# A change to a kernel

A Trainium2 kernel in raw Bass. Each change is traced through the code before it is run; then its result is given, and at the end why.

## The inputs

From the reference program:

~~~python
D_MODEL = 1024
BATCH = 1
SEQ = 512
DEPTH = 1
HEAD_DIM = 64
N_HEADS_SB = 8
N_HEADS_FOX = 8
D_SB = N_HEADS_SB * HEAD_DIM
D_FOX = N_HEADS_FOX * HEAD_DIM
D_FF = 2816
CONV_WIDTH = 3
Q_BLOCK = 128
LN_EPS = 1e-5
DEEPNORM_ALPHA = (2.0 * DEPTH) ** 0.25
DEEPNORM_BETA = (8.0 * DEPTH) ** -0.25
FORGET_BIAS_MEAN = 3.0
SPLIT_SIZES = (D_SB, D_SB, D_SB, D_FOX, D_FOX, D_FOX, N_HEADS_FOX, D_MODEL, D_MODEL)
SPLIT_POINTS = tuple(int(v) for v in np.cumsum(SPLIT_SIZES)[:-1])
N_IN = int(sum(SPLIT_SIZES))
kernel_name = 'hybrid_stickbreak_fox_convglu_deepnorm'
_drawn_inputs = setup_inputs
def setup_inputs(seed: int = 0) -> dict:
    key = jax.random.key(seed)
    ks = jax.random.split(key, 16)
    f32 = jnp.float32
    x = jax.random.normal(ks[0], (BATCH, SEQ, D_MODEL), f32)
    col_scale = np.ones((N_IN,), np.float32)
    bounds = (0,) + SPLIT_POINTS + (N_IN,)
    for idx in (2, 5):
        col_scale[bounds[idx]:bounds[idx + 1]] = DEEPNORM_BETA
    bias_offset = np.zeros((N_IN,), np.float32)
    bias_offset[bounds[6]:bounds[7]] = FORGET_BIAS_MEAN
    w_in = jax.random.normal(ks[1], (DEPTH, D_MODEL, N_IN), f32) * D_MODEL ** -0.5 * jnp.asarray(col_scale)
    b_in = 0.02 * jax.random.normal(ks[2], (DEPTH, N_IN), f32) + jnp.asarray(bias_offset)
    w_proj_sb = jax.random.normal(ks[3], (DEPTH, D_SB, D_MODEL), f32) * D_SB ** -0.5 * DEEPNORM_BETA
    w_proj_fox = jax.random.normal(ks[4], (DEPTH, D_FOX, D_MODEL), f32) * D_FOX ** -0.5 * DEEPNORM_BETA
    w_out = jax.random.normal(ks[5], (DEPTH, D_MODEL, D_MODEL), f32) * D_MODEL ** -0.5 * DEEPNORM_BETA
    ln1_g = 1.0 + 0.02 * jax.random.normal(ks[6], (DEPTH, D_MODEL), f32)
    ln1_b = 0.02 * jax.random.normal(ks[7], (DEPTH, D_MODEL), f32)
    w_up = jax.random.normal(ks[8], (DEPTH, D_MODEL, 2 * D_FF), f32) * D_MODEL ** -0.5
    w_conv = jax.random.normal(ks[9], (DEPTH, CONV_WIDTH, D_FF), f32) * CONV_WIDTH ** -0.5
    b_conv = 0.02 * jax.random.normal(ks[10], (DEPTH, D_FF), f32)
    w_down = jax.random.normal(ks[11], (DEPTH, D_FF, D_MODEL), f32) * D_FF ** -0.5 * DEEPNORM_BETA
    ln2_g = 1.0 + 0.02 * jax.random.normal(ks[12], (DEPTH, D_MODEL), f32)
    ln2_b = 0.02 * jax.random.normal(ks[13], (DEPTH, D_MODEL), f32)
    return {'x': x, 'w_in': w_in, 'b_in': b_in, 'w_proj_sb': w_proj_sb,
            'w_proj_fox': w_proj_fox, 'w_out': w_out, 'ln1_g': ln1_g, 'ln1_b': ln1_b,
            'w_up': w_up, 'w_conv': w_conv, 'b_conv': b_conv, 'w_down': w_down,
            'ln2_g': ln2_g, 'ln2_b': ln2_b}
def setup_inputs(seed=0):
    import zlib
    import numpy as np
    out = dict(_drawn_inputs(seed))
    spreads = {}
    factors = {'ln1_b': 2.741, 'b_conv': 8.0, 'ln2_g': 2.892, 'ln2_b': 2.747}
    for name, (base, spread) in spreads.items():
        noise = np.random.default_rng([zlib.crc32(name.encode()), seed]).standard_normal(out[name].shape)
        drawn = base * np.exp(spread * noise) if base else spread * noise
        out[name] = __import__('jax').numpy.asarray(drawn.astype(out[name].dtype))
    for name, factor in factors.items():
        out[name] = (out[name] * factor).astype(out[name].dtype)
    return out
~~~

## The kernel

This version passes the check below. Parts that the changes do not touch are left out, as marked.

~~~python
import concourse.bass as bass
from concourse import mybir
from contextlib import ExitStack
P = 128
D_MODEL = 1024
SEQ = 512
HEAD_DIM = 64
D_SB = 512
D_FOX = 512
N_FORGET = 8
D_FF = 2816
CONV_WIDTH = 3
LN_EPS = 1e-5
ALPHA = 2.0 ** 0.25
KB = D_MODEL // P
SB = SEQ // P
FB = D_FF // P
PAIRS = D_SB // P
HALVES = 2 * PAIRS
NG = 2 * KB
BIG = 1e30
N_F = KB
N_QK0 = N_F + 1
N_PAIR = N_QK0 + 4
# ... lines 25 to 37 left out
FILLS = fills_of_halves()
FIRST = [N_PAIR + sum(map(len, FILLS[:h])) for h in range(HALVES + 1)]
TAIL = HALVES - 1
def shares_of(h):
    if h == 0:
        return 10, 6, 4, 4
    return (4, 12, 4, 4) if len(FILLS[h]) == 3 or h == TAIL else (4, 12, 8, 8)
def banks_of_halves():
    start, fill_banks, mixed_banks = 6, [], []
    for h in range(HALVES):
        n = 3 if h == TAIL else len(FILLS[h])
        fill_banks.append([start if k % 2 == 0 else 13 - start for k in range(n)])
        last = fill_banks[-1][-1]
        mixed_banks.append((last, 13 - last))
        start = 13 - last
    fill_banks[TAIL].append(3)
    return fill_banks, mixed_banks
FILL_BANKS, MIXED_BANKS = banks_of_halves()
QK_BLOCK = {(h // 2 + 1, index): FIRST[h] + k for h in range(HALVES) for k, (kind, index) in enumerate(FILLS[h])
            if kind == "qk"}
N_MERGE = FIRST[HALVES]
N_UP = N_MERGE + KB
N_DOWN = N_UP + 2 * FB
N_BLOCKS = N_DOWN + FB
W_SLOTS = 4
RESIDENT = 5
COL_QK = 0
COL_G = COL_QK + 4 * PAIRS
COL_F = COL_G + NG
COL_CW = COL_F + 1
COL_CB = COL_CW + CONV_WIDTH * FB
COL_SEL = COL_CB + FB
COL_MASK = COL_SEL + 6
N_COLS = COL_MASK + N_FORGET
KEY_OFF = [0, 640, 1024, 512]
QUERY_OFF = [896, 1024, 512, 0]
FLAT = 1280
MASKED = [(384, 1), (768, 2), (1152, 1)]
def layer(nc, xT, x_tok, w_stream, w_out, cols, rows, square, out):
    f32, f32r, bf16 = mybir.dt.float32, mybir.dt.float32r, mybir.dt.bfloat16
    ACT, ALU, AX = mybir.ActivationFunctionType, mybir.AluOpType, mybir.AxisListType
    ds = bass.ds
    K = 1024
# ... lines 81 to 84 left out
    def at(name, shape, dt, offset):
        return nc.alloc_sbuf_tensor_at(name, shape, dt, offset=offset)
# ... lines 87 to 94 left out
    r_lo = at("r_lo", [P, RESIDENT, 1024], f32r, area_o)
    r_hi = at("r_hi", [P, RESIDENT, 1024], f32r, area_a + 44 * K)
    a_hi = at("a_hi", [P, W_SLOTS + 1, SEQ], f32r, area_x)
    a_lo = at("a_lo", [P, W_SLOTS + 1, SEQ], f32r, area_x + 10 * K)
# ... lines 99 to 112 left out
    x1 = at("x1", [P, SB, D_MODEL], f32, area_g)
    ln_rows = at("ln_rows", [P, 4, D_MODEL], f32, area_g + 16 * K)
# ... lines 115 to 144 left out
    ident = at("ident", [P, P], f32, area_c + 2048 + 576)
    ident_bf = at("ident_bf", [P, P], bf16, area_c + 2624 + 1536)
    mask_bf = at("mask_bf", [P, 2, 2, P], bf16, area_c + 2624 + 1792)
    small = area_c + 2624 + 2816
    q_bias = at("q_bias", [P, 4 * PAIRS], f32, small)
    fx_nmax = at("fx_nmax", [P, SB], f32, small + 64)
    fx_sum = at("fx_sum", [P, SB], f32, small + 96)
    fx_rec = at("fx_rec", [P, SB], f32, small + 128)
    bn_parts = at("bn_parts", [P, 2, 6], f32, small + 160)
    bn_mv = at("bn_mv", [P, 2], f32, small + 224)
    ln_var = at("ln_var", [P, 1], f32, small + 256)
    ln_eps = at("ln_eps", [P, 1], f32, small + 416)
    ln_log = at("ln_log", [P, 1], f32, small + 288)
    ln_r0 = at("ln_r0", [P, 1], f32, small + 320)
    ln_nt = at("ln_nt", [P, 1], f32, small + 352)
    ln_r = at("ln_r", [P, 1], f32, small + 384)
    assert COL_MASK + N_FORGET == N_COLS and 4 * N_COLS <= 576
    def plain(ap):
        return ap.bitcast(f32)
    with ExitStack() as ctx:
        ps = ctx.enter_context(nc.psum_tensor("ps", [P, 8 * 512], f32))
        def bank(i):
            return ps[:, 512 * i:512 * (i + 1)]
        SB_PS, FX_PS = 0, 3 * 512
        def sem(name):
            return ctx.enter_context(nc.semaphore(name))
# ... lines 171 to 178 left out
        stored = sem("stored")
# ... lines 180 to 207 left out
        out_done = sem("out_done")
        ln_added, ln_stated, ln_aggred, ln_vared = sem("ln_added"), sem("ln_stated"), sem("ln_aggred"), sem("ln_vared")
        ln_logged, ln_rooted, ln_newton, ln_halved, ln_scale = (sem("ln_logged"), sem("ln_rooted"), sem("ln_newton"),
                                                                sem("ln_halved"), sem("ln_scale"))
        ln_gained, ln_done = sem("ln_gained"), sem("ln_done")
        x1_turned, x1_hi_done, x1_split = sem("x1_turned"), sem("x1_hi_done"), sem("x1_split")
        cv_biased, cv_one, cv_done, gelu_done = sem("cv_biased"), sem("cv_one"), sem("cv_done"), sem("gelu_done")
        act_ready, a_hi_done, a_split = sem("act_ready"), sem("a_hi_done"), sem("a_split")
        STACK = 4 * 16
        N_RESIDENT = N_BLOCKS - RESIDENT
        FREE_MERGE = 4
        FREE_ACT = 2
        block = ctx.enter_context(nc.Block())
        def rows_of(e):
            return slice(HEAD_DIM * e, HEAD_DIM * (e + 1))
        def other_rows(e):
            return rows_of(1 - e)
        def v_of_pair(pair, b):
            return v_all[:, :, ds(pair * P + D_SB * b, P)].rearrange("p s (e d) -> p s e d", e=2)
        def a_slot(f):
            return f % W_SLOTS if f < FB - 1 else W_SLOTS
        @block.sync
        def _(sp):
            def load(n, slot):
                sp.dma_start(w_raw[:, slot, :], w_stream[ds(n, 1), :, :].rearrange("o p c -> p (o c)")
                             if not isinstance(n, int) else w_stream[n, :, :]).then_inc(raw_in[slot], 16)
            def load_x(k):
                sp.dma_start(xT_raw[:, k, :], xT[k, :, :]).then_inc(x_in[k], 16)
# ... lines 236 to 247 left out
            def load_row(r):
                sp.dma_start(ln_rows[:, r, :], rows[1 + r, :].partition_broadcast(P)).then_inc(row_in[r], 16)
            def load_when_free(n):
                sp.wait_ge(block_done, n - (W_SLOTS - 1))
                load(n, n % W_SLOTS)
            def stack(b):
                for e in range(2):
                    own, other = rows_of(e), other_rows(e)
                    q, k = (sb_q[e], sb_k[e]) if b == 0 else (fx_q[e], fx_k[e])
                    k_other = qk_lo[own, 1, :] if b == 0 else k_bias_rows[own, e, :]
                    sp.dma_start(plain(q[other, :]), plain(q[own, :])).then_inc(stack_in[b], 16)
                    sp.dma_start(plain(k[other, :]), plain(k_other)).then_inc(stack_in[b], 16)
# ... lines 260 to 283 left out
            for s in range(SB):
                load_when_free(N_UP + s)
                sp.wait_ge(merged, FREE_MERGE + 2 * s + 2)
                sp.dma_start(x1[:, s, :], x_tok[P * s:P * (s + 1), :]).then_inc(tok_in[s], 16)
                if s < 2:
                    load_row(s)
# ... lines 290 to 296 left out
            for r in range(2, 4):
                load_row(r)
            sp.wait_ge(block_done, N_DOWN)
            for k in range(RESIDENT):
                sp.dma_start(r_raw[:, k, :], w_stream[N_RESIDENT + k, :, :]).then_inc(last_in[k], 16)
            n_loop = (N_RESIDENT - N_DOWN - 4) // 4
            with sp.Fori(0, n_loop) as i:
                for j in range(4):
                    sp.wait_ge(block_done, 4 * i + (N_DOWN + 1 + j))
                    load(4 * i + (N_DOWN + 4 + j), (N_DOWN + j) % 4)
            for n in range(N_DOWN + 4 + 4 * n_loop, N_RESIDENT):
                load_when_free(n)
            for s in range(SB):
                for half_ in range(2):
                    cs = slice(512 * half_, 512 * (half_ + 1))
                    sp.wait_ge(ln_done, 2 * (SB + s) + half_ + 1)
                    sp.dma_start(out[P * s:P * (s + 1), cs], x1[:, s, cs]).then_inc(stored, 16)
            sp.wait_ge(stored, 16 * 2 * SB)
        @block.gpsimd
        def _(pool):
            def low(n, slot):
                pool.wait_ge(hi_ready, n + 1)
                for half_ in range(2):
                    cs = slice(512 * half_, 512 * (half_ + 1))
                    lo = nc.gpsimd.tensor_tensor(w_lo[:, slot, cs], w_raw[:, slot, cs], plain(w_hi[:, slot, cs]),
                                                 ALU.subtract)
                lo.then_inc(lo_ready, 1)
            def v_low(pair):
                for b in range(2):
                    pool.wait_ge(v_hi_done, pair * 2 + (b + 1))
                    nc.gpsimd.tensor_tensor(v_parts[:, b, :, :, 1, :], v_of_pair(pair, b),
                                            plain(v_parts[:, b, :, :, 0, :]), ALU.subtract).then_inc(v_split, 1)
            assert (N_PAIR + 3) % 4 == 0
            with pool.Fori(0, (N_PAIR + 3) // 4) as i:
                for j in range(4):
                    low(4 * i + j, j)
            pool.wait_ge(v_ready, 2 * SB)
            for h in range(HALVES):
                if h % 2 == 0:
                    v_low(h // 2)
                for n in range(FIRST[h] + 3, FIRST[h + 1] + 3):
                    if n <= N_MERGE:
                        low(n, n % 4)
            with pool.Fori(0, 2) as i:
                for j in range(4):
                    d = 4 * i + j
                    low(4 * i + (N_MERGE + 1 + j), (N_MERGE + 1 + j) % 4)
                    pool.wait_ge(wout_hi_done, d + 1)
                    row_block = (slice(None), ds(d, 1))
                    nc.gpsimd.tensor_tensor(wout_lo[row_block].rearrange("p o c -> p (o c)"),
                                            wout_raw[row_block].rearrange("p o c -> p (o c)"),
                                            plain(wout_hi[row_block].rearrange("p o c -> p (o c)")),
                                            ALU.subtract).then_inc(wout_split, 1)
            n_loop = (N_RESIDENT - N_UP - 1) // 4
            with pool.Fori(0, n_loop) as i:
                for j in range(4):
                    low(4 * i + (N_UP + 1 + j), (N_UP + 1 + j) % 4)
            for n in range(N_UP + 1 + 4 * n_loop, N_RESIDENT):
                low(n, n % 4)
            for k in range(RESIDENT):
                pool.wait_ge(hi_ready, N_RESIDENT + k + 1)
                nc.gpsimd.tensor_tensor(r_lo[:, k, :], r_raw[:, k, :], plain(r_hi[:, k, :]),
                                        ALU.subtract).then_inc(lo_ready, 1)
        @block.scalar
        def _(act):
            def table(index):
                act.add_instruction(mybir.InstLoadActFuncSet(
                    name=nc.get_next_instruction_name(), act_func_set_id=index,
                    engine=mybir.EngineType.Activation))
            def arrived(n, slot, turn):
                act.wait_ge(raw_in[slot], turn * 16 + 16)
            def high(n, slot, turn, used):
                arrived(n, slot, turn)
                if used is not None:
                    act.wait_ge(block_done, used)
                nc.scalar.activation(w_hi[:, slot, :], w_raw[:, slot, :], ACT.Copy).then_inc(hi_ready, 1)
            def high_in_order(n):
                high(n, n % 4, n // 4, n - 3 if n >= 4 else None)
# ... lines 375 to 395 left out
            def read_qk(pair, j, bank_, done, free):
                act.wait_ge(block_done, done)
                if free is not None:
                    act.wait_ge(qk_split, free)
                bias = (q_bias if j % 2 == 0 else col)[:, ds(pair * 4 + j, 1)]
                nc.scalar.activation(qk_t[:, j % 2, :], bank(bank_), ACT.Identity, bias=bias,
                                     scale=HEAD_DIM ** -0.5 if j % 2 == 0 else 1.0).then_inc(block_read, 1)
# ... lines 403 to 406 left out
            def read_fill(h, k):
                kind, index = FILLS[h][k]
                if kind == "gate":
                    act.wait_ge(block_done, FIRST[h] + k + 1)
                    nc.scalar.activation(g_all[:, index, :], bank(FILL_BANKS[h][k]), ACT.Identity,
                                         bias=col[:, COL_G + index:COL_G + index + 1]).then_inc(block_read, 1)
                else:
                    pair = h // 2 + 1
                    read_qk(pair, index, FILL_BANKS[h][k], FIRST[h] + k + 1, pair * 4 + (index - 1))
            def fill(h, k):
                if k < len(FILLS[h]):
                    read_fill(h, k)
                    high_in_order(FIRST[h] + k + 3)
# ... lines 420 to 471 left out
            def merged_high(d):
                act.wait_ge(mg_sum, d + 1)
                nc.scalar.activation(mT_hi[:, d, :], bank(MERGE_BANKS[d % 4] + 1), ACT.Copy).then_inc(mg_hi, 1)
# ... lines 475 to 484 left out
            def root(k):
                act.wait_ge(ln_aggred, k + 1)
                nc.scalar.activation(ln_log[:], bn_mv[:, 1:2], ACT.Ln, bias=ln_eps[:]).then_inc(ln_logged, 1)
                act.wait_ge(ln_logged, k + 1)
                nc.scalar.activation(ln_r0[:], ln_log[:], ACT.Exp, scale=-0.5).then_inc(ln_rooted, 1)
            table(SET_LN_EXP)
            def x1_high(s):
                for half_ in range(2):
                    act.wait_ge(x1_turned, 2 * s + half_ + 1)
                    nc.scalar.activation(x1T_hi[:, 4 * half_:4 * half_ + 4, P * s:P * (s + 1)],
                                         bank(2 * s + half_).rearrange("p (k c) -> p k c", c=P),
                                         ACT.Copy).then_inc(x1_hi_done, 1)
            for s in range(SB):
                if s > 0:
# ... lines 499 to 502 left out
            def a_high(f, slot):
                act.wait_ge(act_ready, f + (FREE_ACT + 1))
                if not isinstance(f, int) or W_SLOTS <= f < FB - 1:
                    act.wait_ge(block_done, f + (N_DOWN - W_SLOTS + 1))
                nc.scalar.activation(a_hi[:, slot, :], aT[:, ds(f, 1), :].rearrange("p o c -> p (o c)"),
                                     ACT.Copy).then_inc(a_hi_done, 1)
            def up_pair(i):
                for j in range(2):
# ... lines 511 to 536 left out
                    high(None, m % 4, i + m // 4, 4 * i + (m - 3))
            assert N_DOWN + 4 * n_loop + 5 == N_RESIDENT
            for k in range(RESIDENT):
                act.wait_ge(last_in[k], 16)
                nc.scalar.activation(r_hi[:, k, :], r_raw[:, k, :], ACT.Copy).then_inc(hi_ready, 1)
            for f in range(4 + 4 * n_loop, FB):
                a_high(f, a_slot(f))
            for s in range(SB):
                root(SB + s)
        @block.vector
        def _(dve):
            def split_lo(out_lo, whole, part_hi):
                return nc.vector.tensor_tensor(out_lo, whole, plain(part_hi), ALU.subtract)
            for k in range(KB):
                dve.wait_ge(xhi_ready, k + 1)
                split_lo(xT_lo[:, k, :], xT_raw[:, k, :], xT_hi[:, k, :]).then_inc(xlo_ready, 1)
            dve.wait_ge(const_in, 48)
            nc.vector.tensor_scalar(q_bias[:], col[:, COL_QK:COL_QK + 4 * PAIRS], HEAD_DIM ** -0.5, None,
                                    ALU.mult)
            nc.vector.tensor_copy(ident_bf[:], sq_raw[:, 0, :])
            for side in range(2):
                nc.vector.tensor_copy(mask_bf[:, :, side, :], sq_raw[:, 1:3, :])
            nc.vector.memset(ln_eps[:], LN_EPS)
            nc.vector.memset(f_zero[:], 0.0).then_inc(const_ready, 1)
            dve.wait_ge(vb_in, 16)
            for i, b in enumerate(V_READ):
                s, br = b // 2, b % 2
                if i < 2 * SB - 1:
                    dve.wait_ge(v_summed, i + 1)
                else:
                    dve.wait_ge(block_done, KB)
                nc.vector.tensor_tensor(v_all[:, s, 512 * br:512 * (br + 1)], bank(b),
                                        vb_row[:, 512 * br:512 * (br + 1)], ALU.add).then_inc(v_ready, 1)
            dve.wait_ge(block_done, N_F + 1)
            dve.wait_ge(f_absed, 1)
# ... lines 572 to 576 left out
            dve.wait_ge(f_logged, 1)
            nc.vector.tensor_tensor_scan(f_cum[:], f_log[:], f_zero[:], 0.0, ALU.add, ALU.add).then_inc(f_cumed, 1)
            dve.wait_ge(f_cumed, 1)
            nc.vector.tensor_copy(f_hi[:], f_cum[:]).then_inc(f_split, 1)
# ... lines 581 to 583 left out
            def forget_rows(k, c0, sides):
                nc.vector.tensor_scalar(f_tmp[:], plain(f_lo[:]), col[:, c0 + 1:c0 + 2], col[:, c0 + 2:c0 + 3],
                                        ALU.mult, ALU.add).then_inc(f_part, 1)
                dve.wait_ge(f_part, k + 1)
                for side, r in sides:
                    nc.vector.scalar_tensor_tensor(side, plain(f_hi[r, :]), col[r, c0:c0 + 1], f_tmp[r, :],
                                                   ALU.mult, ALU.add).then_inc(f_ready, 1)
            def select_bias(h, e):
                other = other_rows(e)
                nc.vector.tensor_scalar(q_bias_rows[other, e, :], f_lhs[other, :], col[other, ds(COL_MASK + h, 1)],
                                        None, ALU.mult).then_inc(sel_ready, 1)
            def split_qk(j, m, read):
                dve.wait_ge(block_read, read)
# ... lines 597 to 616 left out
            def split_next(h, j):
                pair = h // 2 + 1
                if h % 2 == 0 or pair == PAIRS:
                    return
                if j < 2:
                    dve.wait_ge(sb_scored, h + 1)
                else:
                    dve.wait_ge(fx_scored, h + 1)
                split_qk(j, pair * 4 + j, QK_BLOCK[pair, j] - N_QK0 + 1)
            def fx_max(h):
                dve.wait_ge(fx_scored, h + 1)
                if h > 0:
                    dve.wait_ge(fx_exped, h * SB)
                for r in range(SB):
                    off, width = QUERY_OFF[r], P * (r + 1)
                    nc.vector.tensor_reduce(fx_nmax[:, r:r + 1], ps[:, FX_PS + off:FX_PS + off + width], AX.X,
                                            ALU.max, negate=True).then_inc(fx_maxed, 1)
            def sb_sums(h):
                dve.wait_ge(sb_relued, h + 1)
                dve.wait_ge(sb_lned, h + 1)
                for r in range(SB):
                    keys = slice(QUERY_OFF[r], QUERY_OFF[r] + P * (r + 1))
                    nc.vector.tensor_tensor_scan(sb_t[:, keys][:, ::-1], sb_t[:, keys][:, ::-1], sb_r[:, keys][:, ::-1],
                                                 0.0, ALU.add, ALU.add).then_inc(sb_summed, 1)
            def half(h):
# ... lines 642 to 653 left out
                for r in range(SB):
                    off, width = QUERY_OFF[r], P * (r + 1)
                    nc.vector.tensor_scalar(fx_p[:, off:off + width], fx_p[:, off:off + width],
                                            fx_rec[:, r:r + 1], None, ALU.mult).then_inc(fx_normed, 1)
                dve.wait_ge(sb_summed, (h + 1) * SB)
                nc.vector.tensor_tensor(sb_t[:], ps[:, SB_PS:SB_PS + FLAT], sb_t[:],
# ... lines 660 to 671 left out
                for b in (1, 0):
# ... lines 673 to 675 left out
                    nc.vector.tensor_tensor(o_sum[b][rows_, :], ps[0:HEAD_DIM, place:place + 512],
                                            o_low[b][rows_, :], ALU.add).then_inc(o_added[b], 1)
                    dve.wait_ge(o_added[b], h + 1)
                    nc.vector.tensor_copy(o_hi, o_sum[b][rows_, :]).then_inc(o_hi_done[b], 1)
# ... lines 680 to 684 left out
            with dve.Fori(0, 2) as i:
                for j in range(4):
# ... lines 687 to 691 left out
                    nc.vector.tensor_tensor(mg_t[:, 0, :], a_bank, g_all[:, ds(d, 1), :].rearrange("p o c -> p (o c)"),
                                            ALU.mult).then_inc(mg_a, 1)
                    nc.vector.tensor_tensor(b_bank, b_bank, g_all[:, ds(d + KB, 1), :].rearrange("p o c -> p (o c)"),
                                            ALU.mult).then_inc(mg_b, 1)
                    dve.wait_ge(mg_a, d + 1)
                    dve.wait_ge(mg_b, d + 1)
                    nc.vector.tensor_tensor(b_bank, b_bank, mg_t[:, 0, :], ALU.add).then_inc(mg_sum, 1)
                    dve.wait_ge(mg_hi, d + 1)
                    split_lo(mT_lo[:, ds(d, 1), :].rearrange("p o c -> p (o c)"), b_bank,
                             mT_hi[:, ds(d, 1), :].rearrange("p o c -> p (o c)")).then_inc(merged, 1)
            def half_of(s, half_):
                return x1[:, s, 512 * half_:512 * (half_ + 1)]
            def ln_add(s, k, half_, bank_):
                part = half_of(s, half_)
                dve.wait_ge(out_done, 2 * k + half_ + 1)
                nc.vector.scalar_tensor_tensor(part, part, ALPHA, bank(bank_), ALU.mult,
                                               ALU.add).then_inc(ln_added, 1)
                dve.wait_ge(ln_added, 2 * k + half_ + 1)
                nc.vector.bn_stats(bn_parts[:, half_, :], part).then_inc(ln_stated, 1)
            def ln_norm(s, k, gain):
                dve.wait_ge(ln_stated, 2 * k + 2)
                nc.vector.bn_aggr(bn_mv[:], bn_parts[:].rearrange("p a b -> p (a b)")).then_inc(ln_aggred, 1)
                dve.wait_ge(ln_aggred, k + 1)
                nc.vector.tensor_scalar(ln_var[:], bn_mv[:, 1:2], LN_EPS, None, ALU.add).then_inc(ln_vared, 1)
                if s == 0:
                    dve.wait_ge(row_in[gain], 16)
                nc.vector.scalar_tensor_tensor(x1[:, s, :], x1[:, s, :], bn_mv[:, 0:1], ln_rows[:, gain, :],
                                               ALU.subtract, ALU.mult).then_inc(ln_gained, 1)
                dve.wait_ge(ln_vared, k + 1)
                dve.wait_ge(ln_rooted, k + 1)
                nc.vector.scalar_tensor_tensor(ln_nt[:], ln_r0[:], ln_r0[:], ln_var[:], ALU.mult,
                                               ALU.mult).then_inc(ln_newton, 1)
                dve.wait_ge(ln_newton, k + 1)
                nc.vector.tensor_scalar(ln_nt[:], ln_nt[:], -0.5, 1.5, ALU.mult, ALU.add).then_inc(ln_halved, 1)
                dve.wait_ge(ln_halved, k + 1)
                nc.vector.tensor_tensor(ln_r[:], ln_nt[:], ln_r0[:], ALU.mult).then_inc(ln_scale, 1)
                dve.wait_ge(ln_scale, k + 1)
                dve.wait_ge(ln_gained, k + 1)
                if s == 0:
                    dve.wait_ge(row_in[gain + 1], 16)
                for half_ in range(2):
                    part = half_of(s, half_)
                    nc.vector.scalar_tensor_tensor(part, part, ln_r[:],
                                                   ln_rows[:, gain + 1, 512 * half_:512 * (half_ + 1)],
                                                   ALU.mult, ALU.add).then_inc(ln_done, 1)
            def x1_low(s):
                for half_ in range(2):
                    dve.wait_ge(x1_hi_done, 2 * s + half_ + 1)
                    where = (slice(None), slice(4 * half_, 4 * half_ + 4), slice(P * s, P * (s + 1)))
                    split_lo(x1T_lo[where], bank(2 * s + half_).rearrange("p (k c) -> p k c", c=P),
                             x1T_hi[where]).then_inc(x1_split, 1)
            for s in range(SB):
                dve.wait_ge(tok_in[s], 16)
                ln_add(s, s, 0, 2 * s)
                if s > 0:
# ... lines 747 to 752 left out
            def up_pair(i):
                for j in range(2):
                    f = 2 * i + j
                    for t, (before, after) in ((1, (cv_biased, cv_one)), (2, (cv_one, cv_done))):
                        dve.wait_ge(before, f + 1)
                        nc.vector.scalar_tensor_tensor(
                            conv[:, j, t:SEQ], ps[:, 512 * 2 * j:512 * (2 * j + 1) - t],
                            col[:, ds(f * CONV_WIDTH + (COL_CW + CONV_WIDTH - 1 - t), 1)], conv[:, j, t:SEQ],
                            ALU.mult, ALU.add).then_inc(after, 1)
                    dve.wait_ge(gelu_done, f + 1)
                    dve.wait_ge(block_done, 4 * i + (N_UP + 2 * j + 2))
                    nc.vector.tensor_tensor(aT[:, ds(f, 1), :].rearrange("p o c -> p (o c)"), bank(2 * j + 1),
                                            gelu[:, j, :], ALU.mult).then_inc(act_ready, 1)
            def a_low(f, slot):
                dve.wait_ge(a_hi_done, f + 1)
                split_lo(a_lo[:, slot, :], aT[:, ds(f, 1), :].rearrange("p o c -> p (o c)"),
                         a_hi[:, slot, :]).then_inc(a_split, 1)
            with dve.Fori(0, FB // 2 - 1) as i:
                up_pair(i)
            a_low(0, 0)
            a_low(1, 1)
            up_pair(FB // 2 - 1)
            n_loop = (FB - 3) // 4
            with dve.Fori(0, n_loop) as i:
                for j in range(4):
                    a_low(4 * i + (j + 2), (j + 2) % 4)
            for f in range(2 + 4 * n_loop, FB):
                a_low(f, a_slot(f))
            for s in range(SB):
                for half_ in range(2):
                    ln_add(s, SB + s, half_, DOWN_BANKS[s][half_])
                ln_norm(s, SB + s, 2)
        @block.tensor
        def _(pe):
            def product(out_, lhs, rhs, start=False, stop=False):
                return nc.tensor.matmul(out_, lhs, rhs, start=start, stop=stop, skip_group_check=True)
            def split_product(out_, l_hi, l_lo, r_hi, r_lo, start, stop):
                product(out_, l_hi, r_hi, start=start)
                product(out_, l_hi, r_lo)
                return product(out_, l_lo, r_hi, stop=stop)
            def weight_ready(n):
                pe.wait_ge(lo_ready, n + 1)
            def column_block(n, slot, bank_, ks=range(KB)):
                weight_ready(n)
                for k in ks:
                    w = (slice(None), slot, slice(P * k, P * (k + 1)))
                    last = split_product(bank(bank_), w_hi[w], w_lo[w], xT_hi[:, k, :], xT_lo[:, k, :],
                                         k == 0, k == KB - 1)
                if KB - 1 in ks:
                    last.then_inc(block_done, 1)
            def v_product(b, k, x_part, w_part, start=False, stop=False):
                s, br = b // 2, b % 2
                return product(bank(b), x_part[:, k, P * s:P * (s + 1)],
                               w_part[:, k % W_SLOTS, 512 * br:512 * (br + 1)], start=start, stop=stop)
# ... lines 807 to 822 left out
            for b in V_READ:
                v_product(b, KB - 1, xT_hi, w_hi)
                v_product(b, KB - 1, xT_lo, w_hi)
                last = v_product(b, KB - 1, xT_hi, w_lo, stop=True)
                last.then_inc(v_summed if b != V_READ[-1] else block_done, 1)
            pe.wait_ge(v_ready, 1)
            column_block(N_F, N_F % 4, 0)
# ... lines 830 to 835 left out
            def masked(base, places, branch):
                for o, n_blocks in places:
                    mask = mask_bf[:, branch, 0:n_blocks, :].rearrange("p s c -> p (s c)")
                    last = product(ps[:, base + o:base + o + P * n_blocks], ident_bf[:], mask)
                return last
# ... lines 841 to 859 left out
                def turned(base, weights):
                    for r in range(SB):
                        for c in range(r + 1):
                            o = base + KEY_OFF[c] + P * (r - c)
                            last = nc.tensor.transpose(
                                ps[:, o:o + P], weights[:, QUERY_OFF[r] + P * c:QUERY_OFF[r] + P * (c + 1)], ident[:])
                    return last
# ... lines 867 to 927 left out
            def turn(s):
                for half_ in range(2):
                    pe.wait_ge(ln_done, 2 * s + half_ + 1)
                    for k in range(4):
                        c = P * (4 * half_ + k)
                        last = nc.tensor.transpose(bank(2 * s + half_)[:, P * k:P * (k + 1)], x1[:, s, c:c + P],
                                                   ident[:])
                    last.then_inc(x1_turned, 1)
            def out_part(s, half_, ks):
                for k in ks:
                    if s == 0 and half_ == 0:
                        pe.wait_ge(merged, FREE_MERGE + max(k, 4) + 1)
                        pe.wait_ge(wout_split, k + 1)
                    ms = (slice(None), k, slice(P * s, P * (s + 1)))
                    ws = (slice(None), k, slice(512 * half_, 512 * (half_ + 1)))
                    last = split_product(bank(2 * s + half_), mT_hi[ms], mT_lo[ms], wout_hi[ws], wout_lo[ws],
                                         k == 0, k == KB - 1)
                if KB - 1 in ks:
                    last.then_inc(out_done, 1)
            for ks in (range(6), range(6, KB)):
                for half_ in range(2):
                    out_part(0, half_, ks)
            for s in range(1, SB):
                out_part(s, 0, range(KB))
                turn(s - 1)
                out_part(s, 1, range(KB))
            def up(n, slot, bank_, start, end):
                weight_ready(n)
                for k in range(KB):
                    w = (slice(None), slot, slice(P * k, P * (k + 1)))
                    last = split_product(bank(bank_)[:, start:end], w_hi[w], w_lo[w], x1T_hi[:, k, start:end],
                                         x1T_lo[:, k, start:end], k == 0 and start == 0, k == KB - 1)
                if end == SEQ:
                    last.then_inc(block_done, 1)
# ... lines 962 to 968 left out
            for n in range(N_UP, N_UP + 3):
                up(n, n % 4, n - N_UP, most, SEQ)
            up(N_UP + 3, (N_UP + 3) % 4, 3, 0, SEQ)
            with pe.Fori(1, FB // 2) as i:
                for j in range(2):
                    pe.wait_ge(act_ready, 2 * i + (j + 1))
                    for g in range(2):
                        m = 2 * j + g
                        up(4 * i + (N_UP + m), (N_UP + m) % 4, m, 0, SEQ)
            def down(s, half_, f, slot_a, w_part_hi, w_part_lo, slot_w):
                as_ = (slice(None), slot_a, slice(P * s, P * (s + 1)))
                ws = (slice(None), slot_w, slice(512 * half_, 512 * (half_ + 1)))
                return split_product(bank(DOWN_BANKS[s][half_]), a_hi[as_], a_lo[as_], w_part_hi[ws], w_part_lo[ws],
                                     isinstance(f, int) and f == 0, isinstance(f, int) and f == FB - 1)
            for tokens in ((0, 1), (2, 3)):
                for f in range(2):
                    pe.wait_ge(a_split, f + 1)
                    weight_ready(f + N_DOWN)
                    for s in tokens:
                        if s >= 2:
                            pe.wait_ge(act_ready, FREE_ACT + FB - 3 + s)
                        for half_ in range(2):
                            last = down(s, half_, f, f, w_hi, w_lo, (N_DOWN + f) % 4)
                    if s == SB - 1:
                        last.then_inc(block_done, 1)
            def down_block(f, place):
                pe.wait_ge(a_split, f + 1)
                weight_ready(f + N_DOWN)
                for s in range(SB):
                    for half_ in range(2):
                        last = down(s, half_, f, place, w_hi, w_lo, (N_DOWN + place) % 4)
                last.then_inc(block_done, 1)
            n_loop = (FB - RESIDENT - 2) // 4
            with pe.Fori(0, n_loop) as i:
                for j in range(4):
                    down_block(4 * i + (j + 2), (j + 2) % 4)
            for f in range(2 + 4 * n_loop, FB - RESIDENT):
                down_block(f, f % 4)
            for s in range(SB):
                for half_ in range(2):
                    for f in range(FB - RESIDENT, FB):
                        if s == 0 and half_ == 0:
                            pe.wait_ge(a_split, f + 1)
                            weight_ready(N_DOWN + f)
                        last = down(s, half_, f, a_slot(f), r_hi, r_lo, f - (FB - RESIDENT))
                    last.then_inc(out_done, 1)
V_READ = (0, 6, 7, 1, 2, 3, 4, 5)
MERGE_BANKS = (0, 2, 4, 6)
DOWN_BANKS = ((4, 5), (6, 7), (0, 1), (2, 3))
SET_SIGMOID, SET_LN_EXP, SET_GELU = 2, 6, 10
def kernel(x, w_in, b_in, w_proj_sb, w_proj_fox, w_out, ln1_g, ln1_b, w_up, w_conv, b_conv, w_down, ln2_g, ln2_b):
    import numpy as np
    import concourse.bacc as bacc
    from concourse.bass_utils import run_bass_kernel_spmd
    x2, w_in, b_in = np.asarray(x)[0], np.asarray(w_in)[0], np.asarray(b_in)[0]
    w_out, w_up, w_down = np.asarray(w_out)[0], np.asarray(w_up)[0], np.asarray(w_down)[0]
    w_proj = np.concatenate([np.asarray(w_proj_sb)[0], np.asarray(w_proj_fox)[0]], axis=0)
    w_conv, b_conv = np.asarray(w_conv)[0], np.asarray(b_conv)[0]
    q_sb, k_sb, v_sb, q_fx, k_fx, v_fx, f0, g0 = (0, 512, 1024, 1536, 2048, 2560, 3072, 3072 + N_FORGET)
    def columns(w, start):
        return w[:, start:start + P].reshape(KB, P, P).transpose(1, 0, 2).reshape(P, KB * P)
    head_of = (np.arange(P) // 4) % N_FORGET
    v_cols = np.concatenate([w_in[:, v_sb:v_sb + D_SB], w_in[:, v_fx:v_fx + D_FOX]], axis=1)
    stream = [v_cols[P * k:P * (k + 1)] for k in range(KB)]
    stream.append(columns(w_in[:, f0:f0 + N_FORGET][:, head_of], 0))
    qk = lambda p: [columns(w_in, c + P * p) for c in (q_sb, k_sb, q_fx, k_fx)]
    gate = lambda g: columns(w_in, g0 + P * g)
    stream += qk(0)
    for h in range(HALVES):
        stream += [qk(h // 2 + 1)[i] if kind == "qk" else gate(i) for kind, i in FILLS[h]]
    for d in range(KB):
        stream += [columns(w_proj, P * d)]
    for f in range(FB):
        stream += [columns(w_up, P * f), columns(w_up, D_FF + P * f)]
    stream += [w_down[P * f:P * (f + 1)] for f in range(FB)]
    assert len(stream) == N_BLOCKS
    row = np.arange(P)
    sel = np.zeros((P, 6 + N_FORGET), np.float32)
    for c, r, value in ((0, 0, -1), (1, 1, -1), (2, 2, 1), (2, 3, 1), (3, 2, 1), (4, 3, 1), (5, 0, 1), (5, 1, 1)):
        sel[row % 4 == r, c] = value
    for h in range(N_FORGET):
        sel[row % HEAD_DIM // 4 == h, 6 + h] = 1
    vectors = [b_in[c + P * p:c + P * (p + 1)] for p in range(PAIRS) for c in (q_sb, k_sb, q_fx, k_fx)]
    vectors += [b_in[g0 + P * g:g0 + P * (g + 1)] for g in range(NG)]
    vectors += [b_in[f0:f0 + N_FORGET][head_of]]
    vectors += [w_conv[t, P * f:P * (f + 1)] for f in range(FB) for t in range(CONV_WIDTH)]
    vectors += [b_conv[P * f:P * (f + 1)] for f in range(FB)]
    cols = np.concatenate([np.stack(vectors, axis=1), sel], axis=1)
    v_bias = np.concatenate([b_in[v_sb:v_sb + D_SB], b_in[v_fx:v_fx + D_FOX]])
    rows = np.stack([v_bias] + [np.asarray(a)[0] for a in (ln1_g, ln1_b, ln2_g, ln2_b)])
    a, b = np.arange(P)[:, None], np.arange(P)[None, :]
    square = np.stack([a == b, -BIG * (b >= a), -BIG * (b > a)],
                      axis=1).astype(np.float32)
    arrays = {"xT_in": x2.T.reshape(KB, P, SEQ), "x_tok_in": x2, "w_stream_in": np.stack(stream),
              "w_out_in": w_out, "cols_in": cols, "rows_in": rows, "square_in": square}
    arrays = {name: np.ascontiguousarray(value) for name, value in arrays.items()}
    nc = bacc.Bacc("TRN2", target_bir_lowering=False, num_devices=1)
    args = [nc.dram_tensor(name, value.shape, mybir.dt.from_np(value.dtype), kind="ExternalInput").ap()
            for name, value in arrays.items()]
    out = nc.dram_tensor("out_dram", (SEQ, D_MODEL), mybir.dt.float32, kind="ExternalOutput").ap()
    layer(nc, *args, out)
    result = run_bass_kernel_spmd(nc, [arrays], core_ids=[0])
    return result.results[0]["out_dram"].reshape(1, SEQ, D_MODEL)
~~~

## The check

Each version is built for the chip and then run in the instruction-level simulator with its race detector on. The run must end, and the outputs must be finite and agree with the reference within bounds. A version can fail by a data race, a semaphore race, a deadlock, NaN or inf, wrong values, a read of memory that it has not written, or a refusal by the build. The simulator fills memory that was never written with NaN and refuses most reads of bytes that still belong to an earlier tile. The race detector takes semaphore waits and drains, with what follows from them, as order. Queue order serves between TensorE's matmuls and transposes, except in the row-tile case below; on another engine it does not order a compute instruction's write after an earlier compute instruction's read, whatever the distance. It also counts as data races, when nothing orders them, two engines on one PSUM bank and 32-partition quadrant, reads included; two matmuls from different row tiles of one tiling mode into one bank and quadrant; and two Pool instructions in which different Q7 cores both read or both write the same 16 partitions, the cores being counted from each operand's start partition. A wait on an engine's compute instruction covers its earlier compute instructions. Most reads of SBUF or PSUM bytes last written under another tensor's name are refused, padding included.

## Change 1, to the kernel above

~~~diff
--- before.py
+++ after.py
@@ -151,9 +151,11 @@
     fx_sum = at("fx_sum", [P, SB], f32, small + 96)
     fx_rec = at("fx_rec", [P, SB], f32, small + 128)
     bn_parts = at("bn_parts", [P, 2, 6], f32, small + 160)
+    bn_last = at("bn_last", [P, 4, 6], f32, small)
     bn_mv = at("bn_mv", [P, 2], f32, small + 224)
     ln_var = at("ln_var", [P, 1], f32, small + 256)
     ln_eps = at("ln_eps", [P, 1], f32, small + 416)
+    ln_half3 = at("ln_half3", [P, 1], f32, small + 448)
     ln_log = at("ln_log", [P, 1], f32, small + 288)
     ln_r0 = at("ln_r0", [P, 1], f32, small + 320)
     ln_nt = at("ln_nt", [P, 1], f32, small + 352)
@@ -222,6 +224,8 @@
             return slice(HEAD_DIM * e, HEAD_DIM * (e + 1))
         def other_rows(e):
             return rows_of(1 - e)
+        def pieces_of(s, half_):
+            return ((0, 256), (256, 512)) if (s, half_) == (SB - 1, 1) else ((0, 512),)
         def v_of_pair(pair, b):
             return v_all[:, :, ds(pair * P + D_SB * b, P)].rearrange("p s (e d) -> p s e d", e=2)
         def a_slot(f):
@@ -308,10 +312,15 @@
                 load_when_free(n)
             for s in range(SB):
                 for half_ in range(2):
-                    cs = slice(512 * half_, 512 * (half_ + 1))
-                    sp.wait_ge(ln_done, 2 * (SB + s) + half_ + 1)
+                    if (s, half_) == (SB - 1, 1):
+                        cs = slice(512, 768)
+                        done = 4 * SB
+                    else:
+                        cs = slice(512 * half_, 512 * (half_ + 1))
+                        done = 2 * (SB + s) + half_ + 1
+                    sp.wait_ge(ln_done, done)
                     sp.dma_start(out[P * s:P * (s + 1), cs], x1[:, s, cs]).then_inc(stored, 16)
-            sp.wait_ge(stored, 16 * 2 * SB)
+            sp.wait_ge(stored, 16 * (2 * SB + 1))
         @block.gpsimd
         def _(pool):
             def low(n, slot):
@@ -543,6 +552,17 @@
                 a_high(f, a_slot(f))
             for s in range(SB):
                 root(SB + s)
+            last = 2 * SB
+            act.wait_ge(ln_rooted, last)
+            nc.scalar.activation(ln_nt[:], ln_r0[:], ACT.Copy, scale=ln_r0[:]).then_inc(ln_newton, 1)
+            act.wait_ge(ln_newton, last)
+            act.wait_ge(ln_vared, last)
+            nc.scalar.activation(ln_nt[:], ln_nt[:], ACT.Identity, bias=ln_half3[:],
+                                 scale=ln_var[:]).then_inc(ln_halved, 1)
+            act.wait_ge(ln_halved, last)
+            nc.scalar.activation(ln_r[:], ln_nt[:], ACT.Copy, scale=ln_r0[:]).then_inc(ln_scale, 1)
+            act.wait_ge(ln_done, 4 * SB + 1)
+            act.dma_start(out[P * (SB - 1):P * SB, 768:1024], x1[:, SB - 1, 768:1024]).then_inc(stored, 16)
         @block.vector
         def _(dve):
             def split_lo(out_lo, whole, part_hi):
@@ -557,6 +577,7 @@
             for side in range(2):
                 nc.vector.tensor_copy(mask_bf[:, :, side, :], sq_raw[:, 1:3, :])
             nc.vector.memset(ln_eps[:], LN_EPS)
+            nc.vector.memset(ln_half3[:], 1.5)
             nc.vector.memset(f_zero[:], 0.0).then_inc(const_ready, 1)
             dve.wait_ge(vb_in, 16)
             for i, b in enumerate(V_READ):
@@ -708,32 +729,47 @@
                                                ALU.add).then_inc(ln_added, 1)
                 dve.wait_ge(ln_added, 2 * k + half_ + 1)
                 nc.vector.bn_stats(bn_parts[:, half_, :], part).then_inc(ln_stated, 1)
-            def ln_norm(s, k, gain):
-                dve.wait_ge(ln_stated, 2 * k + 2)
-                nc.vector.bn_aggr(bn_mv[:], bn_parts[:].rearrange("p a b -> p (a b)")).then_inc(ln_aggred, 1)
+            def ln_norm(s, k, gain, parts=bn_parts):
+                last_one = k == 2 * SB - 1
+                dve.wait_ge(ln_stated, 2 * k + (4 if last_one else 2))
+                nc.vector.bn_aggr(bn_mv[:], parts[:].rearrange("p a b -> p (a b)")).then_inc(ln_aggred, 1)
                 dve.wait_ge(ln_aggred, k + 1)
-                nc.vector.tensor_scalar(ln_var[:], bn_mv[:, 1:2], LN_EPS, None, ALU.add).then_inc(ln_vared, 1)
+                if last_one:
+                    nc.vector.tensor_scalar(ln_var[:], bn_mv[:, 1:2], LN_EPS, -0.5, ALU.add,
+                                            ALU.mult).then_inc(ln_vared, 1)
+                else:
+                    nc.vector.tensor_scalar(ln_var[:], bn_mv[:, 1:2], LN_EPS, None, ALU.add).then_inc(ln_vared, 1)
                 if s == 0:
                     dve.wait_ge(row_in[gain], 16)
                 nc.vector.scalar_tensor_tensor(x1[:, s, :], x1[:, s, :], bn_mv[:, 0:1], ln_rows[:, gain, :],
                                                ALU.subtract, ALU.mult).then_inc(ln_gained, 1)
-                dve.wait_ge(ln_vared, k + 1)
-                dve.wait_ge(ln_rooted, k + 1)
-                nc.vector.scalar_tensor_tensor(ln_nt[:], ln_r0[:], ln_r0[:], ln_var[:], ALU.mult,
-                                               ALU.mult).then_inc(ln_newton, 1)
-                dve.wait_ge(ln_newton, k + 1)
-                nc.vector.tensor_scalar(ln_nt[:], ln_nt[:], -0.5, 1.5, ALU.mult, ALU.add).then_inc(ln_halved, 1)
-                dve.wait_ge(ln_halved, k + 1)
-                nc.vector.tensor_tensor(ln_r[:], ln_nt[:], ln_r0[:], ALU.mult).then_inc(ln_scale, 1)
+                if not last_one:
+                    dve.wait_ge(ln_vared, k + 1)
+                    dve.wait_ge(ln_rooted, k + 1)
+                    nc.vector.scalar_tensor_tensor(ln_nt[:], ln_r0[:], ln_r0[:], ln_var[:], ALU.mult,
+                                                   ALU.mult).then_inc(ln_newton, 1)
+                    dve.wait_ge(ln_newton, k + 1)
+                    nc.vector.tensor_scalar(ln_nt[:], ln_nt[:], -0.5, 1.5, ALU.mult, ALU.add).then_inc(ln_halved, 1)
+                    dve.wait_ge(ln_halved, k + 1)
+                    nc.vector.tensor_tensor(ln_r[:], ln_nt[:], ln_r0[:], ALU.mult).then_inc(ln_scale, 1)
                 dve.wait_ge(ln_scale, k + 1)
                 dve.wait_ge(ln_gained, k + 1)
                 if s == 0:
                     dve.wait_ge(row_in[gain + 1], 16)
-                for half_ in range(2):
-                    part = half_of(s, half_)
-                    nc.vector.scalar_tensor_tensor(part, part, ln_r[:],
-                                                   ln_rows[:, gain + 1, 512 * half_:512 * (half_ + 1)],
+                for start, end in ((0, 512), (512, 768), (768, 1024)) if last_one else ((0, 512), (512, 1024)):
+                    part = x1[:, s, start:end]
+                    nc.vector.scalar_tensor_tensor(part, part, ln_r[:], ln_rows[:, gain + 1, start:end],
                                                    ALU.mult, ALU.add).then_inc(ln_done, 1)
+            def last_add(s):
+                k = 2 * SB - 1
+                for q in range(4):
+                    part = x1[:, s, 256 * q:256 * (q + 1)]
+                    dve.wait_ge(out_done, 2 * k + max(q, 1))
+                    nc.vector.scalar_tensor_tensor(part, part, ALPHA,
+                                                   bank(DOWN_BANKS[s][q // 2])[:, 256 * (q % 2):256 * (q % 2 + 1)],
+                                                   ALU.mult, ALU.add).then_inc(ln_added, 1)
+                    dve.wait_ge(ln_added, 2 * k + q + 1)
+                    nc.vector.bn_stats(bn_last[:, q, :], part).then_inc(ln_stated, 1)
             def x1_low(s):
                 for half_ in range(2):
                     dve.wait_ge(x1_hi_done, 2 * s + half_ + 1)
@@ -779,6 +815,10 @@
             for f in range(2 + 4 * n_loop, FB):
                 a_low(f, a_slot(f))
             for s in range(SB):
+                if s == SB - 1:
+                    last_add(s)
+                    ln_norm(s, SB + s, 2, bn_last)
+                    break
                 for half_ in range(2):
                     ln_add(s, SB + s, half_, DOWN_BANKS[s][half_])
                 ln_norm(s, SB + s, 2)
@@ -975,10 +1015,10 @@
                     for g in range(2):
                         m = 2 * j + g
                         up(4 * i + (N_UP + m), (N_UP + m) % 4, m, 0, SEQ)
-            def down(s, half_, f, slot_a, w_part_hi, w_part_lo, slot_w):
+            def down(s, half_, f, slot_a, w_part_hi, w_part_lo, slot_w, start=0, end=512):
                 as_ = (slice(None), slot_a, slice(P * s, P * (s + 1)))
-                ws = (slice(None), slot_w, slice(512 * half_, 512 * (half_ + 1)))
-                return split_product(bank(DOWN_BANKS[s][half_]), a_hi[as_], a_lo[as_], w_part_hi[ws], w_part_lo[ws],
+                ws = (slice(None), slot_w, slice(512 * half_ + start, 512 * half_ + end))
+                return split_product(bank(DOWN_BANKS[s][half_])[:, start:end], a_hi[as_], a_lo[as_], w_part_hi[ws], w_part_lo[ws],
                                      isinstance(f, int) and f == 0, isinstance(f, int) and f == FB - 1)
             for tokens in ((0, 1), (2, 3)):
                 for f in range(2):
@@ -1006,12 +1046,13 @@
                 down_block(f, f % 4)
             for s in range(SB):
                 for half_ in range(2):
-                    for f in range(FB - RESIDENT, FB):
-                        if s == 0 and half_ == 0:
-                            pe.wait_ge(a_split, f + 1)
-                            weight_ready(N_DOWN + f)
-                        last = down(s, half_, f, a_slot(f), r_hi, r_lo, f - (FB - RESIDENT))
-                    last.then_inc(out_done, 1)
+                    for start, end in pieces_of(s, half_):
+                        for f in range(FB - RESIDENT, FB):
+                            if s == 0 and half_ == 0:
+                                pe.wait_ge(a_split, f + 1)
+                                weight_ready(N_DOWN + f)
+                            last = down(s, half_, f, a_slot(f), r_hi, r_lo, f - (FB - RESIDENT), start, end)
+                        last.then_inc(out_done, 1)
 V_READ = (0, 6, 7, 1, 2, 3, 4, 5)
 MERGE_BANKS = (0, 2, 4, 6)
 DOWN_BANKS = ((4, 5), (6, 7), (0, 1), (2, 3))
~~~

### Trace

1. The diff, hunk by hunk.
- Names: `bn_last` [P,4,6] f32 at `small` (96 bytes); `ln_half3` [P,1] at `small + 448`.
- `pieces_of`: two 256-column pieces for (s, half_) = (3, 1), otherwise one of 512.
- SP store: the last half stores only 512:768 after `ln_done` 16; the final `stored` wait becomes 16 * 9.
- ACT tail: three activations for Newton on `ln_nt` and `ln_r`, then a store of 768:1024 after `ln_done` 17.
- DVE constants: memset of `ln_half3` to 1.5.
- `ln_norm`: a `last_one` branch at k = 7, with three final parts. `last_add`: four quarters with `bn_stats` into `bn_last`.
- DVE final loop: s = 3 uses `last_add`, then breaks.
- PE: `down` takes start and end; the final loop iterates over pieces and increments `out_done` per piece.

2. Names. `bn_last` covers small+0 to small+96, that is `q_bias` (0 to 64), `fx_nmax` (64 to 80), and ends at `fx_sum` (96). Are old bytes read under the new name? No: `last_add` writes all four rows `bn_last[:, q, :]`, and `ln_norm` waits `ln_stated, 2 * k + 4` before `bn_aggr` reads them. Readers of `q_bias` on ACT (`read_qk`) and of `fx_nmax` belong to the attention phase. Their results feed the merge, then x1, then the down product, so DVE's waits on `out_done` come long after. `ln_half3` is at 448, past `ln_eps` (416 to 420); what lies above in the layout is in lines left out. Its memset precedes `f_zero`'s, whose increment on `const_ready` covers it. ACT reads it only after `ln_vared` 8, a later DVE increment, so it is written and visible.

3. `ln_done`. The first norm gives 8, the second gives 6 for s = 0 to 2, and the last gives 3: 17. SP waits 2*(4+3)+1 = 15 for 0:512, then `4 * SB` = 16 for 512:768. ACT waits 17 for 768:1024. Each wait matches the part written. `stored` takes eight SP DMAs and one ACT DMA, 144, and the only wait is `16 * (2 * SB + 1)` = 144. As no smaller value is awaited, the two queues sharing the semaphore cannot confuse it.

4. Newton on ACT at k = 7. `ln_var` becomes (var + eps) * -0.5. ACT computes r0*r0, then times `ln_var` plus 1.5, then times r0: the same formula as DVE's. `last` is 8; `ln_rooted` counts four roots and four more, so 8 is reached by `root(7)`. `ln_newton`, `ln_halved` and `ln_scale` each get seven from DVE and the eighth from ACT. Is the eighth ordered after DVE's seventh? `root` waits `ln_aggred` 8, issued by DVE after its k = 6 work, and a wait covers that engine's earlier instructions. That also orders ACT's write of `ln_r` after the k = 6 reads of `ln_r`. ACT's own chain waits on each semaphore between its instructions. Per-partition scale and bias operands are what the Trainium skill's ScalarE page allows for ACTIVATE.

5. Counts in `last_add`. `ln_added` enters at 14 and rises to 18, awaited as 14+q+1. `ln_stated` enters at 14, reaches 18, awaited as 18. Four equal groups of 256 aggregate to the same mean and variance. Nothing hangs here.

6. `out_done`. The output projection gives 8. The down phase gives one each for s = 0 to 2 (six, to 14), one for (3, 0) reaching 15, then pieces of (3, 1) reaching 16 and 17. `dve.wait_ge(out_done, 2 * k + max(q, 1))` with k = 7 waits 15, 15, 16, 17 for q = 0 to 3. So each quarter's columns are complete when it is read, and the values are right.

7. Accumulation of the pieces. In the final loop f runs 17 to 21, so start is never set; bank 3 was opened by f = 0 over 512 columns, and its bits remain set. Splitting the columns just adds to the existing sums. Nothing is lost here.

8. Banks. Does q = 2 share a bank with running TensorE work? `DOWN_BANKS[3]` is (2, 3). For q = 0 and 1 DVE reads bank 2 while TensorE writes bank 3: distinct. For q = 2, DVE reads `bank(DOWN_BANKS[s][q // 2])[:, 0:256]`, bank 3 columns 0:256, after `out_done` 16. TensorE has just incremented to 16 and goes straight on to piece (256, 512): `bank(DOWN_BANKS[s][half_])[:, start:end]`, again bank 3, 15 matmuls over all 128 partitions. The PE waits inside the piece loop are guarded by `s == 0 and half_ == 0`, so none stands before it.

9. Could another edge order them? DVE's wait is only for 16; the next, 17, comes at q = 3, after q = 2 is issued. TensorE waits for nothing DVE does. The columns are disjoint, but the Trainium skill's PSUM page says that two engines on one bank and quadrant collide even at disjoint columns, and it demands guarding by bank and quadrant. All four quadrants are touched by both.

10. q = 3 waits 17, after the last matmul, so it is clean. The ACT store and SP stores read disjoint x1 columns that DVE has finished.

11. Weighing: the arithmetic, counts and aliases close. The fault is q = 2's read of bank 3 unordered with TensorE's second piece in bank 3, present on every schedule because no edge exists. Forecast: the race detector reports a PSUM bank conflict between VectorE and TensorE.

Verdict before the run: it fails with a data race (chance of passing: 4 in 100).

### Result

The version failed with a data race.

~~~text
PsumBankConflict: PSUM bank conflict (core 0): DVE READ(ps) and the earlier PE WRITE(ps) both use PSUM bank 3, partitions 0-31, and nothing orders them: the earlier instruction is PE instruction #3535 and engine DVE is only synchronized with PE instructions through #3520.
Prior Instruction I-5300 :  PE Matmult out=[dt.float32@ps_set+1792:[[4096, 128], [1, 256]]] in=[dt.float32r@r_hi_58_set+4864:[[5120, 128], [1, 256]], dt.float32r@a_lo_60_set+2432:[[2560, 128], [1, 128]]] start_tensor_calc=False stop_tensor_calc=True tile_size=(128, 128) tile_position=(0, 0)  update:S[out_done]++1
Current Instruction I-2490 : DVE TensorScalarPtr wait:S[out_done]>=16 out=[dt.float32@x1_75_set+3584:[[4096, 128], [1, 256]]] in=[dt.float32@x1_75_set+3584:[[4096, 128], [1, 256]], 1.189207115002721, dt.float32@ps_set+1536:[[4096, 128], [1, 256]]] op0=AluOpType.mult reverse0=False op1=AluOpType.add reverse1=False apply_transpose=False is_tensor_scalar_addr=False is_scalar_tensor_tensor=True is_tensor_tensor_scan=False negate_second_output=False  update:S[ln_added]++1
~~~

## Trying a fix

Step 8 found it: the DVE read at `ps` offset 1536, waiting only for `out_done` 16, meets PE #3535, whose write at 1792 raises `out_done` to 17; both use bank 3. The wait for q = 2 must be 17, so that the whole bank is finished.

~~~diff
--- before.py
+++ after.py
@@ -765,5 +765,5 @@
                 for q in range(4):
                     part = x1[:, s, 256 * q:256 * (q + 1)]
-                    dve.wait_ge(out_done, 2 * k + max(q, 1))
+                    dve.wait_ge(out_done, 2 * k + 1 + 2 * (q // 2))
                     nc.vector.scalar_tensor_tensor(part, part, ALPHA,
                                                    bank(DOWN_BANKS[s][q // 2])[:, 256 * (q % 2):256 * (q % 2 + 1)],
~~~

The waits become 15, 15, 17, 17, so bank 2 is read after its last matmul and bank 3 after both pieces. TensorE's total of 17 is unchanged and it waits for nothing here, so no deadlock arises. The ScalarE tail, now reached for the first time, is the remaining risk: its pointer scales, and the bytes of `ln_half3`, whose neighbours lie partly in left-out lines. The printed counts close, so a pass is likely. Chance of passing: 86 in 100.

The patched version passed the check.

The pass confirms that q = 2's early read was the fault, and the tail after it now ran to the end; the patched version was not run on a chip. The patch cures the fault. It gives up q = 2's overlap with the second piece, so `pieces_of` brings no earlier read and nothing waits for `out_done` 16. "must be 17" holds only while both pieces share bank 3 and TensorE does not wait for q = 2's read before it writes the second piece. Changing the bank in the final loop alone would not give the right sums: `DOWN_BANKS` uses all eight banks, and the sums of f = 0 to 16 for both pieces already lie in bank 3.

## Why change 1 failed

The PSUM page gives the rule: two engines may not use one bank and 32-partition quadrant unordered, reads included, even at disjoint columns. Before the change, one `out_done` increment followed all matmuls of half (3, 1), and `ln_add` waited for it, so no TensorE write to bank 3 was left.

A chip would be harmed when the accesses overlap: the PSUM page reports error status 1004 and mostly wrong data for colliding readers (not run).

The trace in hindsight. The forecast before the first run was right, and steps 8 and 9 decided it. Recounted and holding: `ln_done` 17, `stored` 144, `ln_added` and `ln_stated` 18, `out_done` 17, and f from 17 to 21. Step 6's waits gave complete columns, but that did not make bank 3 free of TensorE writes. The first run stopped before the Newton chain of step 4 and the final stores; the patched version ran both and passed, which agrees with steps 3 and 4.

To carry over. When a matmul group's output is split into pieces signalled one by one so that a reader can start early, check that the pieces still to be written lie in another PSUM bank or another quadrant, or that the reader waits for them, or that TensorE waits for the reader before it writes them; disjoint columns of one bank and quadrant do not separate TensorE from VectorE or ScalarE.
